# A change to a kernel

A Trainium2 kernel in Tile. Each change is traced through the code before it is run; then its result is given, and at the end why.

## The inputs

From the reference program:

~~~python
D_MODEL = 1024
BATCH = 1
SEQ = 256
DEPTH = 2
HEAD_DIM = D_MODEL // 16
A_HEADS = 4
B_HEADS = 4
C_HEADS = 8
C_KV_HEADS = 2
DIFF_DK = HEAD_DIM // 2
DIFF_DV = HEAD_DIM
CMP_LEN = 32
CMP_STRIDE = 16
CMP_HIDDEN = 2 * HEAD_DIM
SLC_BLOCK = 64
SLC_TOPN = 16
NSA_WINDOW = 512
SWA_WINDOW = 128
QBLK = 128
N_EXPERTS = 8
TOP_K = 2
D_FF_EXPERT = 7 * D_MODEL // 2
D_FF_DENSE = 2816
MOE_BLK = 256
PLE_DIM = 256
LN_EPS = 1e-5
NEG_INF = -1e30
FORCE_SCORE = 1e9
DN_ALPHA = (2 * DEPTH) ** 0.25
DN_BETA = (8 * DEPTH) ** -0.25
N_DENSE = (DEPTH + 1) // 2
N_MOE = DEPTH // 2
PROJ_SIZES = (A_HEADS * HEAD_DIM, 6 * HEAD_DIM, 3 * A_HEADS,
              B_HEADS * 2 * DIFF_DK, B_HEADS * 2 * DIFF_DK, B_HEADS * DIFF_DV,
              C_HEADS * HEAD_DIM, C_KV_HEADS * HEAD_DIM, C_KV_HEADS * HEAD_DIM)
N_PROJ = sum(PROJ_SIZES)
kernel_name = 'hybrid_nsa_diff_swa_moe_deepnorm'
_drawn_inputs = setup_inputs
def setup_inputs(seed: int = 0) -> dict:
    key = jax.random.key(seed)
    keys = iter(jax.random.split(key, 32))
    def nrm(shape, scale):
        return jax.random.normal(next(keys), shape, jnp.float32) * scale
    D = D_MODEL
    return {
        'x': nrm((BATCH, SEQ, D), 1.0),
        'p': nrm((DEPTH, BATCH, SEQ, PLE_DIM), 1.0),
        'w_in': nrm((DEPTH, D, N_PROJ), D ** -0.5),
        'cmp_pos': nrm((DEPTH, 2, CMP_LEN, HEAD_DIM), 0.1),
        'cmp_w1': nrm((DEPTH, 2, CMP_LEN * HEAD_DIM, CMP_HIDDEN), (CMP_LEN * HEAD_DIM) ** -0.5),
        'cmp_w2': nrm((DEPTH, 2, CMP_HIDDEN, HEAD_DIM), CMP_HIDDEN ** -0.5),
        'diff_lambda': nrm((DEPTH, 4, DIFF_DK), 0.1),
        'diff_subln': 1.0 + nrm((DEPTH, DIFF_DV), 0.1),
        'sinks': nrm((DEPTH, C_HEADS), 1.0),
        'w_out': nrm((DEPTH, D, D), D ** -0.5 * DN_BETA),
        'ln1_g': 1.0 + nrm((DEPTH, D), 0.1),
        'ln1_b': nrm((DEPTH, D), 0.02),
        'ffn_w_gate': nrm((N_DENSE, D, D_FF_DENSE), D ** -0.5),
        'ffn_w_up': nrm((N_DENSE, D, D_FF_DENSE), D ** -0.5),
        'ffn_w_down': nrm((N_DENSE, D_FF_DENSE, D), D_FF_DENSE ** -0.5 * DN_BETA),
        'moe_router': nrm((N_MOE, D, N_EXPERTS), D ** -0.5),
        'moe_w_gate': nrm((N_MOE, N_EXPERTS, D, D_FF_EXPERT), D ** -0.5),
        'moe_w_up': nrm((N_MOE, N_EXPERTS, D, D_FF_EXPERT), D ** -0.5),
        'moe_w_down': nrm((N_MOE, N_EXPERTS, D_FF_EXPERT, D), D_FF_EXPERT ** -0.5 * DN_BETA),
        'ln2_g': 1.0 + nrm((DEPTH, D), 0.1),
        'ln2_b': nrm((DEPTH, D), 0.02),
        'ple_gate': nrm((DEPTH, D, D), D ** -0.5),
        'ple_proj': nrm((DEPTH, PLE_DIM, D), PLE_DIM ** -0.5 * DN_BETA),
        'ln3_g': 1.0 + nrm((DEPTH, D), 0.1),
        'ln3_b': nrm((DEPTH, D), 0.02),
    }
def setup_inputs(seed=0):
    import zlib
    import numpy as np
    out = dict(_drawn_inputs(seed))
    spreads = {}
    factors = {'cmp_pos': 4.46, 'diff_lambda': 4.611}
    for name, (base, spread) in spreads.items():
        noise = np.random.default_rng([zlib.crc32(name.encode()), seed]).standard_normal(out[name].shape)
        drawn = base * np.exp(spread * noise) if base else spread * noise
        out[name] = __import__('jax').numpy.asarray(drawn.astype(out[name].dtype))
    for name, factor in factors.items():
        out[name] = (out[name] * factor).astype(out[name].dtype)
    return out
~~~

## The kernel

This version passes the check below. Parts that the changes do not touch are left out, as marked.

~~~python
import math
from contextlib import ExitStack
import concourse.bass as bass
import concourse.tile as tile
from concourse import mybir
from concourse._compat import with_exitstack
F32 = mybir.dt.float32
F32R = mybir.dt.float32r
BF16 = mybir.dt.bfloat16
I32 = mybir.dt.int32
AF = mybir.ActivationFunctionType
OP = mybir.AluOpType
AX = mybir.AxisListType
DEPTH, T, D, P = 2, 256, 1024, 128
NB = T // P
KD = D // P
HD = 64
N_PROJ = 2188
D_FFN, D_EXP, N_EXP, PLE = 2816, 3584, 8, 256
N_CMP = 15
ALPHA = (2 * DEPTH) ** 0.25
EPS = 1e-5
BIG = 1e30
_S = [2.0 ** (-8.0 * i / 16) for i in range(1, 17)]
SLOPES_C, SLOPES_A, SLOPES_B = _S[:8], _S[8::2], _S[9::2]
GELU = 2.0 * math.sqrt(2.0 / math.pi)
def dram(t, offset, ap):
    return bass.AP(tensor=t.tensor, offset=t.offset + offset, ap=ap)
@with_exitstack
def tile_decoder_trunk(
    ctx: ExitStack, tc: tile.TileContext,
    x, p, w_in, cmp_pos, cmp_w1, cmp_w2, diff_lambda, diff_subln, sinks, w_out, ln1_g, ln1_b,
    ffn_w_gate, ffn_w_up, ffn_w_down, moe_router, moe_w_gate, moe_w_up, moe_w_down, ln2_g, ln2_b,
    ple_gate, ple_proj, ln3_g, ln3_b, out,
):
    nc = tc.nc
    const = ctx.enter_context(tc.tile_pool(name="const", bufs=1))
    ring = ctx.enter_context(tc.tile_pool(name="ring", bufs=5))
    spl = ctx.enter_context(tc.tile_pool(name="spl", bufs=1))
    act = ctx.enter_context(tc.tile_pool(name="act", bufs=1))
    small = ctx.enter_context(tc.tile_pool(name="small", bufs=6))
    psum = ctx.enter_context(tc.tile_pool(name="psum", bufs=1, space=bass.MemoryType.PSUM))
    phase = {}
    def open_phase(name):
        st = ExitStack()
        phase["pool"] = st.enter_context(tc.tile_pool(name=name, bufs=1))
        return st
    def ph(shape, tag, dt=F32, bufs=1):
        return phase["pool"].tile(list(shape), dt, name=tag, tag=tag, bufs=bufs)
    def x_tile():
        return act.tile([P, D], F32, name="x", tag="x", bufs=4)
    def mbank(shape, dt=F32):
        return psum.tile(shape, dt, name="m", tag="m", bufs=4)
    def abank(shape, dt=F32):
        return psum.tile(shape, dt, name="a", tag="a", bufs=4)
    def raw(parts, width):
        t = ring.tile([P, 2048], F32, name="raw", tag="raw")
        for dst, src in parts:
            nc.sync.dma_start(dst(t[:, :width]), src)
        return t[:, :width]
    def split_tiles():
        return (spl.tile([P, 2048], F32R, name="hi", tag="hi", bufs=3),
                spl.tile([P, 2048], F32R, name="lo", tag="lo", bufs=2))
    def split(hi, lo, src):
        nc.scalar.copy(hi, src)
        nc.vector.tensor_sub(lo, src, hi.bitcast(F32))
    def load_split(parts, width):
        t = raw(parts, width)
        hi, lo = split_tiles()
        split(hi[:, :width], lo[:, :width], t)
        return hi, lo
    def mm3(o, lh, ll, rh, rl, start, stop):
        nc.tensor.matmul(o, lh, rh, start=start, stop=False)
        nc.tensor.matmul(o, ll, rh, start=False, stop=False)
        nc.tensor.matmul(o, lh, rl, start=False, stop=stop)
    def w2k(shape=(P, 512), dt=F32):
        return ph(shape, "w2", dt, bufs=6)
    xt = []
# ... lines 79 to 82 left out
    ip = const.tile([P, P], F32, name="ip", tag="ip")
    nc.gpsimd.iota(ip, pattern=[[1, P]], base=0, channel_multiplier=-1, allow_small_or_imprecise_dtypes=True)
    ident = const.tile([P, P], F32, name="ident", tag="ident")
    nc.vector.tensor_scalar(ident, ip, 0.0, None, op0=OP.is_equal)
    identb = const.tile([P, P], BF16, name="identb", tag="identb")
    nc.vector.tensor_copy(identb, ident)
    swap = const.tile([P, P], F32, name="swap", tag="swap")
    nc.vector.tensor_copy(swap[:, :HD], ident[:, HD:])
    nc.vector.tensor_copy(swap[:, HD:], ident[:, :HD])
    before = const.tile([P, P], BF16, name="before", tag="before")
    nc.vector.tensor_scalar(before, ip, 0.0, None, op0=OP.is_gt)
    ones_b = const.tile([P, P], BF16, name="ones_b", tag="ones_b")
    nc.vector.memset(ones_b, 1.0)
    neg_half = const.tile([P, 4], F32, name="neg_half", tag="neg_half")
    nc.vector.memset(neg_half, -0.5)
    NA, NBB, NCC = 0, 4, 8
    dcmp = const.tile([P, NB, N_CMP], F32, name="dcmp", tag="dcmp")
    nc.gpsimd.iota(dcmp, pattern=[[P, NB], [-16, N_CMP]], base=-31, channel_multiplier=1,
                   allow_small_or_imprecise_dtypes=True)
    mcmp = const.tile([P, NB, N_CMP], F32, name="mcmp", tag="mcmp")
    nc.vector.tensor_scalar(mcmp, dcmp, 0.0, BIG, op0=OP.is_lt, op1=OP.mult)
    nbcmp = const.tile([P, NB, 4, N_CMP], F32, name="nbcmp", tag="nbcmp")
    for h in range(4):
        nc.vector.scalar_tensor_tensor(nbcmp[:, :, h, :], dcmp, SLOPES_A[h], mcmp, op0=OP.mult, op1=OP.add)
    any_cmp = const.tile([P, NB], F32, name="any_cmp", tag="any_cmp")
    nc.vector.tensor_scalar(any_cmp, dcmp[:, :, 0], 0.0, None, op0=OP.is_ge)
    hblk = const.tile([P, 4], F32, name="hblk", tag="hblk")
    nc.gpsimd.iota(hblk, pattern=[[-N_CMP, 4]], base=0, channel_multiplier=1, allow_small_or_imprecise_dtypes=True)
    hblk2 = const.tile([P, 4], F32, name="hblk2", tag="hblk2")
    nc.vector.tensor_scalar(hblk2, hblk, float(N_CMP), None, op0=OP.is_lt)
    nc.vector.scalar_tensor_tensor(hblk, hblk, 0.0, hblk2, op0=OP.is_ge, op1=OP.mult)
    slot_i = const.tile([P, P], F32, name="slot_i", tag="slot_i")
    nc.gpsimd.iota(slot_i, pattern=[[1, P]], base=0, channel_multiplier=0, allow_small_or_imprecise_dtypes=True)
    tie = const.tile([P, N_EXP, N_EXP], F32, name="tie", tag="tie")
# ... lines 117 to 119 left out
    kcb = const.tile([P, 2, N_CMP], F32, name="kcb", tag="kcb")
    nc.vector.memset(kcb, 0.0)
    dl = const.tile([P, DEPTH, 2, 2, 32], F32, name="dl", tag="dl")
    sk = const.tile([P, DEPTH, 8], F32, name="sk", tag="sk")
    sub = const.tile([P, DEPTH, HD], F32, name="sub", tag="sub")
    pos = const.tile([HD, P], F32, name="pos", tag="pos")
    cw2 = const.tile([P, DEPTH, 2, P], F32, name="cw2", tag="cw2")
    rout = const.tile([P, KD, N_EXP], F32, name="rout", tag="rout")
    def load_small():
        nc.sync.dma_start(dl.rearrange("p a b c d -> p (a b c d)"), dram(diff_lambda, 0, [[0, P], [1, DEPTH * 128]]))
        nc.sync.dma_start(sk.rearrange("p a b -> p (a b)"), dram(sinks, 0, [[0, P], [1, DEPTH * 8]]))
        nc.sync.dma_start(sub.rearrange("p a b -> p (a b)"), dram(diff_subln, 0, [[0, P], [1, DEPTH * HD]]))
        nc.sync.dma_start(pos, dram(cmp_pos, 0, [[P, HD], [1, P]]))
        for s in range(2):
            nc.sync.dma_start(cw2[:, :, :, s * HD:(s + 1) * HD], cmp_w2.rearrange("l j k n -> k l j n"))
        nc.sync.dma_start(rout, moe_router[0].rearrange("(k p) e -> p k e", p=P))
    nlam = const.tile([P, DEPTH], F32, name="nlam", tag="nlam")
    nsk = const.tile([P, DEPTH, 8], F32, name="nsk", tag="nsk")
    posT = const.tile([P, HD], F32, name="posT", tag="posT")
    def prep_small():
        pr = small.tile([P, DEPTH, 2, 32], F32, name="pr", tag="pr", bufs=1)
        nc.vector.tensor_mul(pr, dl[:, :, :, 0, :], dl[:, :, :, 1, :])
        sm = small.tile([P, DEPTH, 2], F32, name="sm", tag="sm", bufs=1)
        nc.vector.tensor_reduce(sm, pr, axis=AX.X, op=OP.add)
        em = small.tile([P, DEPTH, 2], F32, name="em", tag="em", bufs=1)
# ... lines 145 to 154 left out
    def to_T(src, want_f, hl=True):
        xf = ph([P, KD, P], "xf", bufs=2) if want_f else None
        xh = act.tile([P, KD, P], F32R, name="xh", tag="xh", bufs=3) if hl else None
        xl = act.tile([P, KD, P], F32R, name="xl", tag="xl", bufs=3) if hl else None
        for g in range(2):
            t = mbank([P, 4, P])
            for k in range(4):
                c = (4 * g + k) * P
                nc.tensor.transpose(t[:, k, :], src[:, c:c + P], ident)
            s = slice(4 * g, 4 * g + 4)
            if want_f:
                nc.vector.tensor_copy(xf[:, s], t)
            if hl:
                split(xh[:, s], xl[:, s], t)
        return xf, xh, xl
    def layer_norm(y, mean_sum, g, bb):
        st = small.tile([P, 6], F32, name="st", tag="st")
        nc.vector.tensor_scalar(st[:, 0:1], mean_sum[:, 0:1], mean_sum[:, 1:2], -1.0 / D, op0=OP.add, op1=OP.mult)
        z = x_tile()
        nc.scalar.activation(z, y, AF.Square, bias=st[:, 0:1], accum_out=st[:, 1:2])
        nc.vector.scalar_tensor_tensor(y, y, st[:, 0:1], g, op0=OP.add, op1=OP.mult)
        nc.vector.tensor_scalar(st[:, 2:3], st[:, 1:2], 1.0 / D, EPS, op0=OP.mult, op1=OP.add)
        nc.gpsimd.tensor_tensor(st[:, 3:4], st[:, 2:3], neg_half[:, 0:1], op=OP.pow)
        for n in range(2):
            s = slice(512 * n, 512 * n + 512)
            nc.vector.scalar_tensor_tensor(z[:, s], y[:, s], st[:, 3:4], bb[:, s], op0=OP.mult, op1=OP.add)
        return z
    def load_ln(g, bb, i):
        t = act.tile([P, 2, D], F32, name="lnp", tag="lnp", bufs=1)
        nc.sync.dma_start(t[:, 0, :], dram(g, i * D, [[0, P], [1, D]]))
        nc.sync.dma_start(t[:, 1, :], dram(bb, i * D, [[0, P], [1, D]]))
        return t
    def res_ln(xb, acc, lnp):
        y = x_tile()
        ms = small.tile([P, 2], F32, name="ms", tag="ms")
        for n in range(2):
            s = slice(512 * n, 512 * n + 512)
            nc.vector.scalar_tensor_tensor(y[:, s], xb[:, s], ALPHA, acc[n], op0=OP.mult, op1=OP.add,
                                           accum_out=ms[:, n:n + 1])
        return layer_norm(y, ms, lnp[:, 0, :], lnp[:, 1, :])
    def mixers(i, xt):
        attn = open_phase(f"attn{i}")
        at = ph
        def win(c0, n):
            return w_in[i, :, c0:c0 + n].rearrange("(k p) n -> p k n", p=P)
        def wtile(segs):
            n = sum(c for _, c in segs)
            parts, o = [], 0
            for c0, c in segs:
                parts.append((lambda t, o=o, c=c, n=n: t.rearrange("p (k n) -> p k n", n=n)[:, :, o:o + c], win(c0, c)))
                o += c
            return raw(parts, KD * n).rearrange("p (k n) -> p k n", n=n)
        wKa = wtile([(256, 128), (384, 64), (512, 64)])
        wQa = wtile([(0, 256)])
        xT = [to_T(xt[b], True) for b in range(NB)]
        wVr = wtile([(448, 64), (576, 64), (2060, 128)])
        wVb = wtile([(1164, 256)])
        wg = at([P, KD, 12], "wg")
# ... lines 213 to 219 left out
        KA = at([P, 4, T], "KZ")
        nc.gpsimd.memset(KA, 0.0)
        KC = at([P, 2, T], "KC")
# ... lines 223 to 228 left out
        nc.vector.tensor_scalar(m_win, dist, float(P), BIG, op0=OP.is_ge, op1=OP.mult)
        nc.vector.tensor_add(m_win, m_win, m_causal)
        nbias = at([P, 16, T], "nbias")
        def make_bias(hs):
            for h in hs:
                s, m = ((SLOPES_A[h], m_causal) if h < 4 else (SLOPES_B[h - 4], m_causal) if h < 8
                        else (SLOPES_C[h - 8], m_win))
                nc.vector.scalar_tensor_tensor(nbias[:, h, :], dist, s, m, op0=OP.mult, op1=OP.add)
        QA = [at([P, 2, P], f"QA{b}") for b in range(NB)]
        QB = [at([P, 2, P], f"QA{b}") for b in range(NB)]
        QC = [at([P, 4, P], f"QC{b}") for b in range(NB)]
        KV = at([P, 2, T], "KV")
        V = [at([P, 512], f"V{b}") for b in range(NB)]
        gate = [at([P, 12], f"gate{b}") for b in range(NB)]
        def proj(b, o, lhs):
            for k in range(KD):
                nc.tensor.matmul(o, lhs(k), xT[b][0][:, k, :], start=(k == 0), stop=(k == KD - 1))
        mix = [(act.tile([P, KD, P], F32R, name="mh", tag="xh", bufs=3), act.tile([P, KD, P], F32R, name="ml", tag="xl", bufs=3))
# ... lines 247 to 260 left out
        BL = [at([P, 16, 16], f"BL{j}") for j in range(2)]
# ... lines 262 to 294 left out
        hrs = small.tile([16, 2, P], F32, name="hrs", tag="hrs", bufs=1)
        nc.vector.tensor_copy(hrs, hr)
        ht = abank([P, 2, 16])
        for j in range(2):
            nc.tensor.transpose(ht[:, j, :], hrs[:, j, :], ident[:16, :16])
        hs = small.tile([P, 2, 16], F32, name="hs", tag="hs", bufs=1)
        nc.vector.tensor_copy(hs, ht)
        u = small.tile([P, 2, N_CMP], F32, name="u", tag="u", bufs=1)
        nc.vector.tensor_add(u, hs[:, :, 0:15], hs[:, :, 15:16].to_broadcast([P, 2, N_CMP]))
        q = small.tile([P, 2, N_CMP], F32, name="q", tag="q", bufs=1)
# ... lines 305 to 315 left out
        u4 = small.tile([P, 4, N_CMP], F32, name="u4", tag="u4", bufs=1)
# ... lines 317 to 321 left out
        def proj_qc(b, r):
            if r == 0:
                state[f"qc{b}"] = abank([P, 4, P])
            t = state[f"qc{b}"]
            proj(b, t[:, r, :], lambda k: wQc[r // 2][:, k, (r % 2) * P:(r % 2) * P + P])
            if r == 3:
                nc.scalar.activation(QC[b], t, AF.Copy, scale=-HD ** -0.5)
        def proj_kc(b):
            t = abank([P, 2, P])
            proj(b, t[:, 0, :], lambda k: wKc[:, k, :])
            for k in range(KD):
                nc.tensor.matmul(t[:, 1, 0:12], xT[b][0][:, k, :], wg[:, k, :], start=(k == 0), stop=(k == KD - 1))
            for g in range(2):
                pr = slice(g * HD, g * HD + HD)
                nc.vector.tensor_copy(KC[pr, g, b * P:(b + 1) * P], t[pr, 0, :])
            nc.scalar.activation(gate[b], t[:, 1, 0:12], AF.Exp, scale=-1.0)
            nc.vector.tensor_scalar(gate[b], gate[b], 1.0, None, op0=OP.add)
            nc.vector.reciprocal(gate[b], gate[b])
        state = {}
# ... lines 341 to 347 left out
        class Unit:
            def __init__(self, b, maps, scores, finish, pv, keep=None, sink=None):
                self.b, self.maps, self.scores, self.finish, self.pv, self.sink = b, maps, scores, finish, pv, sink
                self.keep = keep or list(range(len(maps)))
            def exps(self):
# ... lines 353 to 355 left out
                mn = small.tile([P, 4], F32, name="mn", tag="mn")
                ls = self.ls = small.tile([P, 4], F32, name="ls", tag="ls")
# ... lines 358 to 363 left out
                if sink is not None:
                    es = self.es = small.tile([P, 4], F32, name="es", tag="es")
# ... lines 366 to 371 left out
            def norm(self):
                n, ls = len(self.maps), self.ls
                if self.sink is not None:
                    nc.vector.tensor_add(ls[:, :n], ls[:, :n], self.es[:, :n])
                nc.vector.reciprocal(ls[:, :n], ls[:, :n])
                self.finish(self.t, ls)
            def turn(self):
                b, n = self.b, len(self.keep)
                o = mbank([P, n, b + 1, P])
                for g, a in enumerate(self.keep):
                    for kb in range(b + 1):
                        nc.tensor.transpose(o[:, g, kb, :], self.t[:, a, kb * P:(kb + 1) * P], ident)
                self.r = at((P, n, b + 1, P), "r", bufs=3)
                nc.scalar.copy(self.r, o)
        def scaled(t, ls, a):
            nc.vector.tensor_scalar(t[:, a, :], t[:, a, :], ls[:, a:a + 1], None, op0=OP.mult)
        def cmp_maps(b):
            s = mbank([P, 4, N_CMP])
            for j in range(2):
                nc.tensor.matmul(s[:, 2 * j:2 * j + 2, :], QA[b][:, j, :], kcb, start=True, stop=True)
            t = small.tile([P, 4, N_CMP], F32, name="tc", tag="tc", bufs=2)
            mn = small.tile([P, 4], F32, name="mn", tag="mn")
            nc.vector.tensor_add(t, s, nbcmp[:, b])
            nc.vector.tensor_reduce(mn, t, axis=AX.X, op=OP.min)
            nc.vector.tensor_sub(t, t, mn[:, :, None].to_broadcast([P, 4, N_CMP]))
            nc.scalar.activation(t, t, AF.Exp, scale=-1.0)
            ls = small.tile([P, 4], F32, name="ls", tag="ls")
            nc.vector.tensor_reduce(ls, t, axis=AX.X, op=OP.add)
            nc.vector.reciprocal(ls, ls)
            nc.vector.scalar_tensor_tensor(ls, ls, any_cmp[:, b:b + 1], gate[b][:, 0:10:3], op0=OP.mult, op1=OP.mult)
            nc.vector.tensor_mul(t, t, ls[:, :, None].to_broadcast([P, 4, N_CMP]))
            tt = mbank([60, P])
            nc.tensor.transpose(tt, t.rearrange("p a b -> p (a b)"), ident)
            ct = small.tile([60, P], F32, name="ct", tag="ct", bufs=2)
            nc.vector.tensor_copy(ct, tt)
            state[f"ct{b}"] = ct
        def unit_a(b, j, maps):
            W, n = P * (b + 1), len(maps)
            def scores(m):
                br, h = m
                return QA[b][:, h // 2, :], KA[:, 2 * (h % 2) + br, :W], h
            def finish(t, ls):
                for o in range(0, n, 2):
                    br, h = maps[o]
                    nc.vector.tensor_mul(ls[:, o:o + 2], ls[:, o:o + 2], gate[b][:, 3 * h + 1 + br:3 * h + 5 + br:3])
                for a in range(n):
                    scaled(t, ls, a)
            def pv(r):
                if j == 0 and maps[0][0] == 0:
                    state[f"OA{b}"] = abank([P, 2, P])
                OA = state[f"OA{b}"]
# ... lines 423 to 432 left out
        def unit_c(b, g, rs):
            W = P * (b + 1)
            def finish(t, ls):
                for a in range(len(rs)):
                    scaled(t, ls, a)
            def pv(r_):
                if g == 0 and rs[0] == 0:
                    state[f"OC{b}"] = abank([P, 4, P])
                OC = state[f"OC{b}"]
                for a, r in enumerate(rs):
                    for kb in range(b + 1):
                        nc.tensor.matmul(OC[g * HD:(g + 1) * HD, r, :], V[kb][:, 384 + HD * g:448 + HD * g],
                                         r_[:, a, kb, :], start=(kb == 0), stop=(kb == b))
                if g == 1 and rs[-1] == 3:
                    split(mix[b][0][:, 4:8, :], mix[b][1][:, 4:8, :], OC)
            return Unit(b, rs, lambda r: (QC[b][:, r, :], KC[:, g, :W], 8 + 4 * g + r), finish, pv, sink=4 * g + rs[0])
        def unit_b(b, maps):
            W, n = P * (b + 1), len(maps)
            def finish(t, ls):
                nc.vector.tensor_scalar(ls[:, 1:n:2], ls[:, 1:n:2], nlam[:, i:i + 1], None, op0=OP.mult)
                for a in range(0, n, 2):
                    scaled(t, ls, a)
                    nc.vector.scalar_tensor_tensor(t[:, a, :], t[:, a + 1, :], ls[:, a + 1:a + 2], t[:, a, :],
                                                   op0=OP.mult, op1=OP.add)
            def pv(r):
                if maps[0] == 0:
                    state[f"OB{b}"] = mbank([P, 4, HD])
                OB = state[f"OB{b}"]
                for a in range(n // 2):
                    h = maps[0] // 2 + a
                    for kb in range(b + 1):
                        nc.tensor.matmul(OB[:, h, :], r[:, a, kb, :], V[kb][:, 128 + HD * h:192 + HD * h],
                                         start=(kb == 0), stop=(kb == b))
                if maps[-1] == 7:
                    finish_b(b, OB)
            return Unit(b, maps, lambda m: (QB[b][:, m // 4, :], state["KB"][:, m, :W], 4 + m // 2), finish, pv,
                        keep=list(range(0, n, 2)))
        def finish_b(b, OB):
            sq = at((P, 4, HD), "t", bufs=5)
            nc.scalar.activation(sq, OB, AF.Square)
            rs = small.tile([P, 4], F32, name="rs", tag="rs", bufs=2)
# ... lines 474 to 483 left out
        def proj_b(b, j):
            if j == 0:
                state[f"qb{b}"] = abank([P, 4, P])
            t = state[f"qb{b}"]
            w = wQb if j < 2 else wKb
            proj(b, t[:, j, :], lambda k: w[:, k, (j % 2) * P:(j % 2) * P + P])
            if j == 3:
                if "KB" not in state:
                    state["KB"] = at([P, 8, T], "KZ")
                    nc.gpsimd.memset(state["KB"], 0.0)
                nc.scalar.activation(QB[b], t[:, 0:2, :], AF.Copy, scale=-32 ** -0.5)
                for g in range(4):
                    pr = slice(32 * g, 32 * g + 32)
                    nc.vector.tensor_copy(state["KB"][pr, g:8:4, b * P:(b + 1) * P], t[pr, 2:4, :])
        acc = [[] for _ in range(NB)]
        order = (0, 2, 3, 1)
        def out_proj(g):
            v = (lambda lo_, hi_: (lambda t: t.rearrange("p (k n) -> p k n", n=D)[lo_:hi_]))
            if g < 2:
                parts = [(v(0, P), w_out[i, 256 * g:256 * g + 256, :].rearrange("(k p) n -> p k n", p=P))]
            else:
                r0 = 512 + (g - 2) * 128
                parts = [(v(s * HD, (s + 1) * HD),
                          w_out[i, r0 + 256 * s:r0 + 256 * s + 128, :].rearrange("(k p) n -> p k n", p=HD))
                         for s in range(2)]
            hi, lo = load_split(parts, 2048)
            for b in range(NB):
                if not acc[b]:
                    acc[b].extend(abank([P, 512]) for _ in range(2))
                for k in range(2):
                    c = 2 * g + k
                    for n in range(2):
                        s = slice(D * k + 512 * n, D * k + 512 * n + 512)
                        mm3(acc[b][n], mix[b][0][:, c, :], mix[b][1][:, c, :], hi[:, s], lo[:, s],
                            g == order[0] and k == 0, g == order[-1] and k == 1)
        units, fill = [], {}
        for b in range(NB):
            n = 4 // (b + 1)
# ... lines 522 to 524 left out
        for b in range(NB):
            n = 4 // (b + 1)
            units += [unit_c(b, g, list(range(o, o + n))) for g in range(2) for o in range(0, 4, n)]
        for b in range(NB):
            n = 4 // (b + 1)
            units += [unit_b(b, list(range(o, o + n))) for o in range(0, 8, n)]
        for a, (b, r) in enumerate((b, r) for b in range(NB) for r in range(4)):
            fill.setdefault(a // 2, []).append(lambda b=b, r=r: proj_qc(b, r))
        for a, (b, j) in enumerate((b, j) for b in range(NB) for j in range(4)):
            fill.setdefault(6 + a // 2, []).append(lambda b=b, j=j: proj_b(b, j))
        fill.setdefault(13, []).append(lambda: out_proj(0))
        fill.setdefault(15, []).append(lambda: out_proj(2))
        fill.setdefault(16, []).append(lambda: out_proj(3))
        cmp_maps(0)
        for a in range(len(units) + 3):
            if a < len(units):
# ... lines 541 to 543 left out
            if 0 <= a - 2 < len(units):
                units[a - 2].turn()
            if 0 <= a - 3 < len(units):
                units[a - 3].pv(units[a - 3].r)
            if a == 0:
                cmp_maps(1)
            for f in fill.get(a, []):
                f()
        lnp = load_ln(ln1_g, ln1_b, i)
        out_proj(1)
        res = [res_ln(xt[b], acc[b], lnp) for b in range(NB)]
        attn.close()
        return res
    def w_cols(w, g, c0, n=512, o=0):
        return (lambda t: t.rearrange("p (k n) -> p k n", n=512)[:, :, o:o + n],
                w[512 * g:512 * g + 512, c0:c0 + n].rearrange("(k p) n -> p k n", p=P))
    def w_rows(w, r0):
        return load_split([(lambda t: t.rearrange("p (k n) -> p k n", n=D),
                            w[r0:r0 + 256, :].rearrange("(k p) n -> p k n", p=P))], 2048)
    def up_mm(tiles, xs):
        ps = [mbank([P, 512]) for _ in xs]
        for g in range(2):
            hi, lo = load_split(tiles(g), 2048)
            for t, (xh, xl) in zip(ps, xs):
                for k in range(4):
                    s = slice(512 * k, 512 * k + 512)
                    mm3(t, xh[:, 4 * g + k, :], xl[:, 4 * g + k, :], hi[:, s], lo[:, s], g + k == 0, g == 1 and k == 3)
        return ps
    def h_T(h):
        n = h.shape[1] // P
        t = mbank([P, n, P])
        for k in range(n):
            nc.tensor.transpose(t[:, k, :], h[:, k * P:(k + 1) * P], ident)
        hh = ph([P, n, P], "hh", F32R, bufs=2)
        hl = ph([P, n, P], "hl", F32R, bufs=2)
        split(hh, hl, t)
        return hh, hl
    def down(accs, hts, w, r0, nk, first, last):
        for g in range(nk // 2):
            hi, lo = w_rows(w, r0 + 256 * g)
            for acc, (hh, hl) in zip(accs, hts):
                for k in range(2):
                    for n in range(2):
                        s = slice(D * k + 512 * n, D * k + 512 * n + 512)
                        mm3(acc[n], hh[:, 2 * g + k, :], hl[:, 2 * g + k, :], hi[:, s], lo[:, s],
                            first and g == 0 and k == 0, last and g == nk // 2 - 1 and k == 1)
    class Chunk:
        def __init__(self, xs, wg, wu, wd, c, n_ff, accs, before=None, after=None):
            self.xs, self.wg, self.wu, self.wd, self.c0 = xs, wg, wu, wd, 512 * c
            self.n = min(512, n_ff - self.c0)
            self.accs, self.first, self.last = accs, c == 0, self.c0 + 512 >= n_ff
            self.before, self.after = before, after
        def gate(self):
# ... lines 597 to 609 left out
            self.u = [t[:, 256:512] for t in ps] if self.n < 512 else None
        def up(self):
            u = self.u or up_mm(lambda g: [w_cols(self.wu, g, self.c0)], self.xs)
            for h, t in zip(self.h, u):
                nc.vector.tensor_mul(h, h, t)
        def turn(self):
            self.ht = [h_T(h) for h in self.h]
        def down(self):
            if callable(self.accs):
                self.accs = self.accs()
            down(self.accs, self.ht, self.wd, self.c0, self.n // P, self.first, self.last)
            if self.after:
                self.after()
    def run_chunks(chunks):
        prev = None
        for ch in [*chunks, None]:
            if ch:
                ch.gate()
            if prev:
                prev.turn()
            if ch:
                ch.up()
            if prev:
                prev.down()
            prev = ch
    def ffn(xt, lnp):
        fctx = open_phase("ffn")
        xT = [to_T(xt[b], False)[1:] for b in range(NB)]
        accs = [[abank([P, 512]) for _ in range(2)] for _ in range(NB)]
        run_chunks([Chunk(xT, ffn_w_gate[0], ffn_w_up[0], ffn_w_down[0], c, D_FFN, accs)
                    for c in range(-(-D_FFN // 512))])
        fctx.close()
        return [res_ln(xt[b], accs[b], lnp) for b in range(NB)]
    def moe(xt, lnp):
        wg, wu, wd = moe_w_gate[0], moe_w_up[0], moe_w_down[0]
        mctx = open_phase("moe")
        mt = ph
        L = mt([P, NB, N_EXP], "L")
        for b in range(NB):
            xf = to_T(xt[b], True, hl=False)[0]
            t = mbank([P, N_EXP])
            for k in range(KD):
                nc.tensor.matmul(t, xf[:, k, :], rout[:, k, :], start=(k == 0), stop=(k == KD - 1))
            nc.vector.tensor_copy(L[:, b, :], t)
        sel = mt([P, NB, N_EXP], "sel")
        selb = mt([P, NB, N_EXP], "selb", BF16)
        G = mt([P, NB, N_EXP], "G")
# ... lines 657 to 691 left out
        slot = mt([P, NB, N_EXP], "slot")
# ... lines 693 to 719 left out
        def gather(e):
# ... lines 721 to 723 left out
            xh = act.tile([P, KD, P], F32R, name="xh", tag="xh", bufs=3)
            xl = act.tile([P, KD, P], F32R, name="xl", tag="xl", bufs=3)
# ... lines 726 to 745 left out
        state = {0: gather(0)}
        def finish(e, acc):
            _, _, gs, ohT = state.pop(e)
            yh = mt([P, D], "xf", F32R, bufs=2)
# ... lines 750 to 759 left out
        chunks, nch = [], D_EXP // 512
        for e in range(N_EXP):
            acc = []
            def accs(acc=acc):
                if not acc:
                    acc.extend(abank([P, 512]) for _ in range(2))
                return [acc]
# ... lines 767 to 773 left out
        with tc.If(full > P):
            with tc.For_i(0, N_EXP, 1) as e:
                def rows(w, r0, n, c0, m):
                    k = n // P
                    return raw([(lambda t: t.rearrange("p (k n) -> p k n", n=m),
                                 w[bass.ds(e, 1), r0:r0 + n, c0:c0 + m].rearrange("o (k p) n -> p (o k) n", p=P))],
                               k * m).rearrange("p (k n) -> p k n", n=m)
                oh = w2k([P, NB, P])
                sl = small.tile([P, NB, 1], F32, name="sl", tag="sl", bufs=1)
                ge = small.tile([P, NB, 1], F32, name="ge", tag="ge", bufs=1)
# ... lines 784 to 798 left out
                gs = small.tile([P, 1], F32, name="gs2", tag="gs2", bufs=1)
# ... lines 800 to 839 left out
        res = [res_ln(xt[b], [f[b][:, 0:512], f[b][:, 512:1024]], lnp) for b in range(NB)]
        mctx.close()
        return res
    def ple_pre(i):
        pT = []
        for b in range(NB):
            pt = ph([P, PLE], "pt")
            nc.sync.dma_start(pt, p[i, 0, b * P:(b + 1) * P, :])
            t = mbank([P, 2, P])
            for k in range(2):
                nc.tensor.transpose(t[:, k, :], pt[:, k * P:(k + 1) * P], ident)
            pth = ph([P, 2, P], "pth", F32R, bufs=2)
            ptl = ph([P, 2, P], "ptl", F32R, bufs=2)
            split(pth, ptl, t)
            pT.append((pth, ptl))
        hi, lo = w_rows(ple_proj[i], 0)
        res = []
        for b in range(NB):
            r = ph([P, D], "pp", bufs=2)
            for n in range(2):
                t = mbank([P, 512])
                for k in range(2):
                    s = slice(D * k + 512 * n, D * k + 512 * n + 512)
                    mm3(t, pT[b][0][:, k, :], pT[b][1][:, k, :], hi[:, s], lo[:, s], k == 0, k == 1)
                nc.scalar.copy(r[:, 512 * n:512 * n + 512], t)
            res.append(r)
        return res
    def ple(i, xt, pp, lnp):
        xT = [to_T(xt[b], False) for b in range(NB)]
        acc = [[abank([P, 512]) for _ in range(2)] for _ in range(NB)]
        for g in range(4):
            hi, lo = w_rows(ple_gate[i], 256 * g)
            for b in range(NB):
                for k in range(2):
                    for n in range(2):
                        s = slice(D * k + 512 * n, D * k + 512 * n + 512)
                        mm3(acc[b][n], xT[b][1][:, 2 * g + k, :], xT[b][2][:, 2 * g + k, :], hi[:, s], lo[:, s],
                            g == 0 and k == 0, g == 3 and k == 1)
        res = []
        for b in range(NB):
            es = []
            for n in range(2):
                s = slice(512 * n, 512 * n + 512)
                t = w2k()
                nc.scalar.activation(t, acc[b][n], AF.Sigmoid)
                nc.vector.tensor_mul(t, t, pp[b][:, s])
                es.append(t)
            res.append(res_ln(xt[b], es, lnp))
        return res
    for i in range(DEPTH):
        xt = mixers(i, xt)
        lnp = load_ln(ln2_g, ln2_b, i)
        xt = ffn(xt, lnp) if i % 2 == 0 else moe(xt, lnp)
        pctx = open_phase(f"ple{i}")
        pp = ple_pre(i)
        xt = ple(i, xt, pp, load_ln(ln3_g, ln3_b, i))
        pctx.close()
    for b in range(NB):
        nc.sync.dma_start(out[0, b * P:(b + 1) * P, :], xt[b])
_INS = ['x', 'p', 'w_in', 'cmp_pos', 'cmp_w1', 'cmp_w2', 'diff_lambda', 'diff_subln', 'sinks', 'w_out', 'ln1_g',
        'ln1_b', 'ffn_w_gate', 'ffn_w_up', 'ffn_w_down', 'moe_router', 'moe_w_gate', 'moe_w_up', 'moe_w_down',
        'ln2_g', 'ln2_b', 'ple_gate', 'ple_proj', 'ln3_g', 'ln3_b']
_OUTS = [((1, 256, 1024), 'float32')]
def kernel(**inputs):
    import numpy as _np
    import concourse.bacc as _bacc
    import concourse.tile as _tile
    from concourse import mybir as _mybir
    from concourse.bass_utils import run_bass_kernel_spmd as _run
    nc = _bacc.Bacc("TRN2", target_bir_lowering=False, num_devices=1)
    arrays, args = {}, []
    for name in _INS:
        a = _np.ascontiguousarray(inputs[name])
        arrays[f"in_{name}_dram"] = a
        args.append(nc.dram_tensor(f"in_{name}_dram", a.shape, _mybir.dt.from_np(a.dtype), kind="ExternalInput").ap())
    for i, (shape, dtype) in enumerate(_OUTS):
        dt = _mybir.dt.from_np(_np.dtype(dtype))
        args.append(nc.dram_tensor(f"out_{i}_dram", shape, dt, kind="ExternalOutput").ap())
# ... lines 918 to 923 left out
~~~

## The check

Each version is built for the chip and then run in the instruction-level simulator with its race detector on. The run must end, and the outputs must be finite and agree with the reference within bounds. A version can fail by a data race, a semaphore race, a deadlock, NaN or inf, wrong values, a read of memory that it has not written, or a refusal by the build. The simulator fills memory that was never written with NaN and refuses most reads of bytes that still belong to an earlier tile. Tile gives a tile its slot at its first write; tiles of one tag take their slots in the order in which the code first writes them, while other ready work may be reordered; a deadlock over slots is found when the kernel is built.

## Change 1, to the kernel above

~~~diff
--- before.py
+++ after.py
@@ -41,9 +41,10 @@
     small = ctx.enter_context(tc.tile_pool(name="small", bufs=6))
     psum = ctx.enter_context(tc.tile_pool(name="psum", bufs=1, space=bass.MemoryType.PSUM))
     phase = {}
-    def open_phase(name):
+    def open_phase(name, **extra):
         st = ExitStack()
         phase["pool"] = st.enter_context(tc.tile_pool(name=name, bufs=1))
+        phase["extra"] = dict(raw=0, hi=0, lo=0) | extra
         return st
     def ph(shape, tag, dt=F32, bufs=1):
         return phase["pool"].tile(list(shape), dt, name=tag, tag=tag, bufs=bufs)
@@ -53,14 +54,22 @@
         return psum.tile(shape, dt, name="m", tag="m", bufs=4)
     def abank(shape, dt=F32):
         return psum.tile(shape, dt, name="a", tag="a", bufs=4)
+    base = dict(raw=5, hi=3, lo=2)
+    turn = dict(raw=0, hi=0, lo=0)
+    def rotating(pool, kind, dt):
+        more = phase["extra"][kind]
+        k = turn[kind] % (base[kind] + more)
+        turn[kind] = k + 1
+        if k < base[kind]:
+            return pool.tile([P, 2048], dt, name=kind, tag=kind, bufs=base[kind])
+        return ph([P, 2048], kind + "2", dt, more)
     def raw(parts, width):
-        t = ring.tile([P, 2048], F32, name="raw", tag="raw")
+        t = rotating(ring, "raw", F32)
         for dst, src in parts:
             nc.sync.dma_start(dst(t[:, :width]), src)
         return t[:, :width]
     def split_tiles():
-        return (spl.tile([P, 2048], F32R, name="hi", tag="hi", bufs=3),
-                spl.tile([P, 2048], F32R, name="lo", tag="lo", bufs=2))
+        return rotating(spl, "hi", F32R), rotating(spl, "lo", F32R)
     def split(hi, lo, src):
         nc.scalar.copy(hi, src)
         nc.vector.tensor_sub(lo, src, hi.bitcast(F32))
@@ -163,21 +172,16 @@
                 nc.tensor.transpose(t[:, k, :], src[:, c:c + P], ident)
             s = slice(4 * g, 4 * g + 4)
             if want_f:
-                nc.vector.tensor_copy(xf[:, s], t)
+                (nc.scalar.copy if g else nc.vector.tensor_copy)(xf[:, s], t)
             if hl:
                 split(xh[:, s], xl[:, s], t)
         return xf, xh, xl
-    def layer_norm(y, mean_sum, g, bb):
-        st = small.tile([P, 6], F32, name="st", tag="st")
-        nc.vector.tensor_scalar(st[:, 0:1], mean_sum[:, 0:1], mean_sum[:, 1:2], -1.0 / D, op0=OP.add, op1=OP.mult)
-        z = x_tile()
-        nc.scalar.activation(z, y, AF.Square, bias=st[:, 0:1], accum_out=st[:, 1:2])
-        nc.vector.scalar_tensor_tensor(y, y, st[:, 0:1], g, op0=OP.add, op1=OP.mult)
-        nc.vector.tensor_scalar(st[:, 2:3], st[:, 1:2], 1.0 / D, EPS, op0=OP.mult, op1=OP.add)
-        nc.gpsimd.tensor_tensor(st[:, 3:4], st[:, 2:3], neg_half[:, 0:1], op=OP.pow)
+    def scale_shift(y, z, st, lnp, var):
+        nc.vector.scalar_tensor_tensor(y, y, st[:, 0:1], lnp[:, 0, :], op0=OP.add, op1=OP.mult)
+        nc.gpsimd.tensor_tensor(st[:, 3:4], var, neg_half[:, 0:1], op=OP.pow)
         for n in range(2):
             s = slice(512 * n, 512 * n + 512)
-            nc.vector.scalar_tensor_tensor(z[:, s], y[:, s], st[:, 3:4], bb[:, s], op0=OP.mult, op1=OP.add)
+            nc.vector.scalar_tensor_tensor(z[:, s], y[:, s], st[:, 3:4], lnp[:, 1, s], op0=OP.mult, op1=OP.add)
         return z
     def load_ln(g, bb, i):
         t = act.tile([P, 2, D], F32, name="lnp", tag="lnp", bufs=1)
@@ -185,13 +189,26 @@
         nc.sync.dma_start(t[:, 1, :], dram(bb, i * D, [[0, P], [1, D]]))
         return t
     def res_ln(xb, acc, lnp):
-        y = x_tile()
-        ms = small.tile([P, 2], F32, name="ms", tag="ms")
+        y, z = x_tile(), x_tile()
+        st = small.tile([P, 6], F32, name="st", tag="st")
         for n in range(2):
             s = slice(512 * n, 512 * n + 512)
             nc.vector.scalar_tensor_tensor(y[:, s], xb[:, s], ALPHA, acc[n], op0=OP.mult, op1=OP.add,
-                                           accum_out=ms[:, n:n + 1])
-        return layer_norm(y, ms, lnp[:, 0, :], lnp[:, 1, :])
+                                           accum_out=st[:, 4 + n:5 + n])
+        nc.vector.tensor_scalar(st[:, 0:1], st[:, 4:5], st[:, 5:6], -1.0 / D, op0=OP.add, op1=OP.mult)
+        nc.scalar.activation(z, y, AF.Square, bias=st[:, 0:1], accum_out=st[:, 1:2])
+        nc.vector.tensor_scalar(st[:, 2:3], st[:, 1:2], 1.0 / D, EPS, op0=OP.mult, op1=OP.add)
+        return scale_shift(y, z, st, lnp, st[:, 2:3])
+    def norm_of(y, lnp):
+        z = x_tile()
+        st = small.tile([P, 6], F32, name="st", tag="st")
+        bn = small.tile([P, 2, 6], F32, name="bn", tag="bn", bufs=2)
+        for n in range(2):
+            nc.vector.bn_stats(bn[:, n, :], y[:, 512 * n:512 * n + 512])
+        nc.vector.bn_aggr(st[:, 1:3], bn)
+        nc.vector.tensor_scalar(st[:, 0:1], st[:, 1:2], -1.0, None, op0=OP.mult)
+        nc.vector.tensor_scalar(st[:, 2:3], st[:, 2:3], EPS, None, op0=OP.add)
+        return scale_shift(y, z, st, lnp, st[:, 2:3])
     def mixers(i, xt):
         attn = open_phase(f"attn{i}")
         at = ph
@@ -497,7 +514,7 @@
                     nc.vector.tensor_copy(state["KB"][pr, g:8:4, b * P:(b + 1) * P], t[pr, 2:4, :])
         acc = [[] for _ in range(NB)]
         order = (0, 2, 3, 1)
-        def out_proj(g):
+        def out_tile(g):
             v = (lambda lo_, hi_: (lambda t: t.rearrange("p (k n) -> p k n", n=D)[lo_:hi_]))
             if g < 2:
                 parts = [(v(0, P), w_out[i, 256 * g:256 * g + 256, :].rearrange("(k p) n -> p k n", p=P))]
@@ -506,16 +523,21 @@
                 parts = [(v(s * HD, (s + 1) * HD),
                           w_out[i, r0 + 256 * s:r0 + 256 * s + 128, :].rearrange("(k p) n -> p k n", p=HD))
                          for s in range(2)]
-            hi, lo = load_split(parts, 2048)
-            for b in range(NB):
-                if not acc[b]:
-                    acc[b].extend(abank([P, 512]) for _ in range(2))
+            state[f"wo{g}"] = load_split(parts, 2048)
+        def out_proj(g, b):
+            hi, lo = state[f"wo{g}"]
+            if not acc[b]:
+                acc[b].extend(abank([P, 512]) for _ in range(2))
+            for n in range(2):
                 for k in range(2):
                     c = 2 * g + k
-                    for n in range(2):
-                        s = slice(D * k + 512 * n, D * k + 512 * n + 512)
-                        mm3(acc[b][n], mix[b][0][:, c, :], mix[b][1][:, c, :], hi[:, s], lo[:, s],
-                            g == order[0] and k == 0, g == order[-1] and k == 1)
+                    s = slice(D * k + 512 * n, D * k + 512 * n + 512)
+                    mm3(acc[b][n], mix[b][0][:, c, :], mix[b][1][:, c, :], hi[:, s], lo[:, s],
+                        g == order[0] and k == 0, g == order[-1] and k == 1)
+        res = [None, None]
+        def close_block(b):
+            out_proj(1, b)
+            res[b] = res_ln(xt[b], acc[b], lnp)
         units, fill = [], {}
         for b in range(NB):
             n = 4 // (b + 1)
@@ -532,9 +554,10 @@
             fill.setdefault(a // 2, []).append(lambda b=b, r=r: proj_qc(b, r))
         for a, (b, j) in enumerate((b, j) for b in range(NB) for j in range(4)):
             fill.setdefault(6 + a // 2, []).append(lambda b=b, j=j: proj_b(b, j))
-        fill.setdefault(13, []).append(lambda: out_proj(0))
-        fill.setdefault(15, []).append(lambda: out_proj(2))
-        fill.setdefault(16, []).append(lambda: out_proj(3))
+        lnp = load_ln(ln1_g, ln1_b, i)
+        for a, g in ((12, 0), (13, 2), (14, 3)):
+            fill.setdefault(a, []).extend([lambda g=g: out_tile(g)] + [lambda g=g, b=b: out_proj(g, b) for b in range(NB)])
+        fill.setdefault(16, []).extend([lambda: out_tile(1), lambda: close_block(0)])
         cmp_maps(0)
         for a in range(len(units) + 3):
             if a < len(units):
@@ -549,9 +572,7 @@
                 cmp_maps(1)
             for f in fill.get(a, []):
                 f()
-        lnp = load_ln(ln1_g, ln1_b, i)
-        out_proj(1)
-        res = [res_ln(xt[b], acc[b], lnp) for b in range(NB)]
+        close_block(1)
         attn.close()
         return res
     def w_cols(w, g, c0, n=512, o=0):
@@ -632,14 +653,106 @@
             if prev:
                 prev.down()
             prev = ch
-    def ffn(xt, lnp):
-        fctx = open_phase("ffn")
-        xT = [to_T(xt[b], False)[1:] for b in range(NB)]
-        accs = [[abank([P, 512]) for _ in range(2)] for _ in range(NB)]
-        run_chunks([Chunk(xT, ffn_w_gate[0], ffn_w_up[0], ffn_w_down[0], c, D_FFN, accs)
-                    for c in range(-(-D_FFN // 512))])
+    def lagged(gens, lag):
+        live, n = list(gens), 0
+        while any(live):
+            for b, g in enumerate(live):
+                if g and n >= b * lag:
+                    try:
+                        next(g)
+                    except StopIteration:
+                        live[b] = None
+            n += 1
+    class Shared:
+        def __init__(self):
+            self.made = {}
+        def get(self, key, make):
+            if key not in self.made:
+                self.made[key] = make()
+            return self.made[key]
+    def ffn_stream(b, x, xs, accs, tiles):
+        wg, wu, wd = ffn_w_gate[0], ffn_w_up[0], ffn_w_down[0]
+        xh, xl = xs
+        nch = -(-D_FFN // 512)
+        def up(kind, c, t):
+            for g in range(2):
+                def make():
+                    if 512 * c + 512 <= D_FFN:
+                        return load_split([w_cols(wg if kind == "g" else wu, g, 512 * c)], 2048)
+                    return load_split([w_cols(wg, g, 512 * c, 256, 0), w_cols(wu, g, 512 * c, 256, 256)], 2048)
+                hi, lo = tiles.get((kind, c, g), make)
+                for k in range(4):
+                    s = slice(512 * k, 512 * k + 512)
+                    mm3(t, xh[:, 4 * g + k, :], xl[:, 4 * g + k, :], hi[:, s], lo[:, s], g + k == 0, g == 1 and k == 3)
+                if g == 0:
+                    yield
+        h = None
+        for c in range(nch + 1):
+            if c < nch:
+                n = min(512, D_FFN - 512 * c)
+                t = mbank([P, 512])
+                yield from up("g", c, t)
+                h_new = w2k((P, n))
+                nc.scalar.activation(h_new, t[:, :n], AF.Silu)
+                yield
+            if h is not None:
+                ht = h_T(h)
+            if c < nch:
+                if n == 512:
+                    t = mbank([P, 512])
+                    yield from up("u", c, t)
+                    nc.vector.tensor_mul(h_new, h_new, t)
+                    yield
+                else:
+                    nc.vector.tensor_mul(h_new, h_new, t[:, 256:512])
+            if h is not None:
+                nk = h.shape[1] // P
+                for g in range(nk // 2):
+                    hi, lo = tiles.get(("d", c - 1, g), lambda: w_rows(wd, 512 * (c - 1) + 256 * g))
+                    for n_ in range(2):
+                        for k in range(2):
+                            s = slice(D * k + 512 * n_, D * k + 512 * n_ + 512)
+                            mm3(accs[n_], ht[0][:, 2 * g + k, :], ht[1][:, 2 * g + k, :], hi[:, s], lo[:, s],
+                                c == 1 and g + k == 0, c == nch and g == nk // 2 - 1 and k == 1)
+                    yield
+            h = h_new
+    def ple_stream(i, b, x, xs, pp, tiles, lnp, res):
+        accs = [abank([P, 512]) for _ in range(2)]
+        for g in range(4):
+            hi, lo = tiles.get(("p", g), lambda: w_rows(ple_gate[i], 256 * g))
+            for n in range(2):
+                for k in range(2):
+                    s = slice(D * k + 512 * n, D * k + 512 * n + 512)
+                    mm3(accs[n], xs[0][:, 2 * g + k, :], xs[1][:, 2 * g + k, :], hi[:, s], lo[:, s],
+                        g == 0 and k == 0, g == 3 and k == 1)
+            if g < 3:
+                yield
+        es = []
+        for n in range(2):
+            t = w2k()
+            nc.scalar.activation(t, accs[n], AF.Sigmoid)
+            nc.vector.tensor_mul(t, t, pp[b][:, 512 * n:512 * n + 512])
+            es.append(t)
+        res[b] = res_ln(x, es, lnp())
+    def ffn_ple(i, xt):
+        fctx = open_phase(f"ffn{i}", hi=2, lo=2)
+        lnp2, lnp3 = load_ln(ln2_g, ln2_b, i), []
+        tiles, pp, res = Shared(), [], [None, None]
+        def ln3():
+            if not lnp3:
+                lnp3.append(load_ln(ln3_g, ln3_b, i))
+            return lnp3[0]
+        def stream(b):
+            x = xt[b]
+            accs = [abank([P, 512]) for _ in range(2)]
+            yield from ffn_stream(b, x, to_T(x, False)[1:], accs, tiles)
+            if not pp:
+                pp.extend(ple_pre(i))
+            x = res_ln(x, accs, lnp2)
+            yield from ple_stream(i, b, x, to_T(x, False)[1:], pp, tiles, ln3, res)
+        lagged([stream(b) for b in range(NB)], 2)
         fctx.close()
-        return [res_ln(xt[b], accs[b], lnp) for b in range(NB)]
+        return res
     def moe(xt, lnp):
         wg, wu, wd = moe_w_gate[0], moe_w_up[0], moe_w_down[0]
         mctx = open_phase("moe")
@@ -888,12 +1001,14 @@
         return res
     for i in range(DEPTH):
         xt = mixers(i, xt)
-        lnp = load_ln(ln2_g, ln2_b, i)
-        xt = ffn(xt, lnp) if i % 2 == 0 else moe(xt, lnp)
-        pctx = open_phase(f"ple{i}")
-        pp = ple_pre(i)
-        xt = ple(i, xt, pp, load_ln(ln3_g, ln3_b, i))
-        pctx.close()
+        if i % 2 == 0:
+            xt = ffn_ple(i, xt)
+        else:
+            xt = moe(xt, load_ln(ln2_g, ln2_b, i))
+            pctx = open_phase(f"ple{i}")
+            pp = ple_pre(i)
+            xt = ple(i, xt, pp, load_ln(ln3_g, ln3_b, i))
+            pctx.close()
     for b in range(NB):
         nc.sync.dma_start(out[0, b * P:(b + 1) * P, :], xt[b])
 _INS = ['x', 'p', 'w_in', 'cmp_pos', 'cmp_w1', 'cmp_w2', 'diff_lambda', 'diff_subln', 'sinks', 'w_out', 'ln1_g',
~~~

### Trace

1. The hunks, in diff order.
- `open_phase`: stores `phase["extra"]`, the counts of extra raw, hi and lo slots.
- `rotating`: raw, hi and lo come from the base tags (5, 3, 2 slots) or from the phase tags `hi2` and `lo2`.
- `to_T`: the second `xf` copy out of PSUM moves to `nc.scalar.copy`.
- `layer_norm` becomes `scale_shift`. `res_ln` takes `y, z` together and puts the sums into `st[:, 4:6]`. `norm_of` is added and never called.
- `out_proj` splits into `out_tile(g)` and `out_proj(g, b)`; `close_block` is new. This touches tags `hi`, `lo`, PSUM tag `a` and `mix`.
- `fill`: output projections move from steps 13, 15, 16 to 12, 13, 14. Group 1 and `res_ln` of block 0 move to step 16. `load_ln` (tag `lnp`, 1 slot) moves ahead of the unit loop.
- After the loop only `close_block(1)` remains.
- `ffn` is replaced by `lagged`, `Shared`, `ffn_stream`, `ple_stream`, `ffn_ple`: tags `a`, `m`, `w2`, `hh`, `hl`, `xh`, `xl`, `x`, `lnp`, `hi2`, `lo2`.
- Main loop: layer 0 calls `ffn_ple`.

2. Unit indices. The lines that add the A units are left out, so their count is taken from the printed ones. With `n = 4 // (b + 1)`, C gives 2 units for b=0 and 4 for b=1. B gives `range(0, 8, 4)` = 2 and `range(0, 8, 2)` = 4. `unit_a(b, j, maps)` with 2 branches × 4 heads = 8 maps gives 2 + 4 in the same way. So A is 0–5, C is 6–11 (b=0: 6, 7; b=1: 8–11), B is 12–17, and the loop runs a = 0..20.
Cross-check with the fill constants: `proj_qc` at steps 0–3 precedes unit 6. `proj_b` at 6 + a // 2 = 6..9 precedes unit 12. The old `out_proj(2)` at 15 followed the last C `pv` at 11 + 3 = 14. All three agree with the count.

3. `pv` of unit u is traced at a = u + 3, and `fill` runs after it in the same trip. Does `out_proj(0, b)` at step 12 find `mix[b][:, 0:2]` written? The last A unit, 5, has its `pv` at a = 8. The writing line is left out; by the count it lies four steps earlier.

4. Step 13 runs `out_tile(2)`, `out_proj(2, 0)`, `out_proj(2, 1)`. With g = 2, `c = 2 * g + k` is 4 and 5, so `mm3` reads `mix[b][0][:, 4:6, :]` and `mix[b][1][:, 4:6, :]`. The printed writer is in `unit_c.pv`:
`if g == 1 and rs[-1] == 3: split(mix[b][0][:, 4:8, :], mix[b][1][:, 4:8, :], OC)`.
For b=0 that is unit 7 (g=1, rs=0..3), `pv` at a = 10: written before the read.
For b=1 the units are 8 (g=0, rs 0,1), 9 (g=0, rs 2,3), 10 (g=1, rs 0,1), 11 (g=1, rs 2,3). Only unit 11 meets the condition, with `pv` at a = 14. At a = 13 only `units[10].pv` has been traced. So `out_proj(2, 1)` reads chunks 4 and 5 of `mix[1]` one step before `split` writes them. Tile draws its dependencies from trace order: the later `split` is ordered after these matmuls, not before.

5. What do those bytes hold? `mix[1]` are tiles of tags `xh` and `xl`, 3 slots each. Earlier in layer 0, `xT = [to_T(xt[b], True) ...]` runs with `hl=True` and fills two slots whole. `mix[0]` is first written before `mix[1]` and takes the third slot. `mix[1]` then takes a slot released by an `xT` tile, and so far holds only its A chunks 0:2. Chunks 4:6 still belong to the earlier `xh`/`xl` tile, and the simulator refuses such a read. Had the slot been fresh, the bytes would be NaN, from an equally unwritten read. This is certain on every schedule, in layer 0.

6. Step 14, `out_proj(3, 1)`, reads chunks 6 and 7 after `units[11].pv` of the same trip: written. Step 16, `close_block(0)`, reads `mix[0][:, 2:4]`. Unit 13 holds maps 4..7, so `finish_b(0, OB)` comes at a = 16, ahead of the fill. Its writing lines are left out.

7. Does a build deadlock come earlier, over PSUM tag `a` (4 slots)? At step 12 `acc[0]` takes two banks and `acc[1]` wants two. `OC1` was first written at a = 11 and is held until the `split` at a = 14. `qb1` was released at 9 and `OC0` at 10. So `acc[1][0]` gets the fourth bank and `acc[1][1]` waits for `OC1`.
`OC1` needs `pv` of units 10 and 11, with `turn` through tag `m`; none of that needs tag `a`. The scheduler may reorder this ready work ahead of the waiting matmuls.
`lo` has 2 slots: `wo0` is held until the `acc[1][1]` matmuls run, `wo2` takes the second, `wo3` waits. No C unit loads weights, so `OC1` completes and the chain unwinds. The order of the matmuls accumulating into `acc[1][1]` does not feed back into `OC1`. One edge remains: the `split` of step 14 follows the early reads of `mix[1][:, 4:6]` as write-after-read. The n=1 reads write `acc[1][1]`, which has no slot until `OC1` is released, and `OC1` is released only after that `split` reads it.

8. That last edge overturns the closing of step 7. The cycle: `split(mix[1][:, 4:8], OC1)` waits for the matmuls of `out_proj(2, 1)` with n=1, which read `mix[1][:, 4:6]`. Those wait for a bank for `acc[1][1]`. The four banks are `acc[0][0]`, `acc[0][1]`, `acc[1][0]` and `OC1`. Can another bank come free? `acc[0]` is released by `close_block(0)`, which needs `wo3` and `wo1`. `wo3` needs a `lo` slot: `lo` of `wo0` and of `wo2` are both still to be read by matmuls into `acc[1][1]`. The attention phase has `extra` lo = 0, so `rotating` always returns tag `lo` with 2 slots. `acc[1][0]` is held to `close_block(1)`. No bank is ever released: a deadlock over slots.

9. `rotating`: with more = 0, k stays below base and behaves as before. In `ffn0` two more `hi2` and two more `lo2` tiles cost 32 KiB a partition. The total cannot be formed from the printed lines, so a refusal for space stays possible.

10. `res_ln`: `st[:, 4:6]` is written by `accum_out` before it is read; `y` is written before `z`. ScalarE reads PSUM legally in `to_T`. In `ffn_stream`, `first` is c == 1, g + k == 0 for each bank and the last chunk has nk = 2. At c = nch, `h = h_new` is harmless. These parts are reached only after the attention of layer 0.

11. Weighing. Two faults share one cause, the move of group 2 to step 13. The unwritten read of step 5 would be met in the simulator. The slot cycle of step 8 is found when the kernel is built, so it comes first, and it holds on every schedule: tag `a` is first written in code order, `OC1` before `acc[0]` and `acc[1]`. It rests on the A count of step 2. The forecast is a deadlock, with the unwritten read second and lack of space third.

Verdict before the run: it deadlocks (chance of passing: 3 in 100).

### Result

The version deadlocked.

~~~text
DeadlockException: Deadlock detected!
Tile lnp_1413 (needed by I-1414, InstDMACopy from kernel.py::188) is waiting for a slot of tag 'lnp' (without tag= or offset=, a tile's tag is its name) of pool 'act' (bufs=1); all of that tag's slots are held by lnp_528.
Tile lo_1215 (needed by I-1217, InstTensorTensor from kernel.py::75) is waiting for a slot of tag 'lo' (without tag= or offset=, a tile's tag is its name) of pool 'spl' (bufs=2); all of that tag's slots are held by lo_1089, lo_1157.
Tile hi_1301 (needed by I-1303, InstTensorCopy from kernel.py::74) is waiting for a slot of tag 'hi' (without tag= or offset=, a tile's tag is its name) of pool 'spl' (bufs=3); all of that tag's slots are held by hi_1088, hi_1156, hi_1214.
Tile a_1107 (needed by I-1114, InstMatmult from kernel.py::82) is waiting for a slot of tag 'a' (without tag= or offset=, a tile's tag is its name) of pool 'psum' (bufs=4); all of that tag's slots are held by a_1050, a_1092, a_1093, a_1106.
Tile pt_2584 (needed by I-2585, InstDMACopy from kernel.py::960) is waiting for a slot of tag 'pt' (without tag= or offset=, a tile's tag is its name) of pool 'ffn0' (bufs=1); all of that tag's slots are held by pt_2575.
Tile raw_1588 (needed by I-1589, InstDMACopy from kernel.py::69) is waiting for a slot of tag 'raw' (without tag= or offset=, a tile's tag is its name) of pool 'ring' (bufs=5); all of that tag's slots are held by raw_1211, raw_1299, raw_1474, raw_1523, raw_1557.
If the tiles on a line above must be live at the same time, raise bufs= for their tag or give some of them another tag.
  line 1033, in kernel: with _tile.TileContext(nc) as tc:
~~~

## Trying a fix

Step 8 found this cycle: `a_1107` is `acc[1][1]`, blocked by `OC1` (`a_1050`) and `acc` banks `a_1092`, `a_1093`, `a_1106`; `lo_1089` and `lo_1157` belong to groups 0 and 2. A repair must trace group 2 after `units[11].pv`, which also cures step 5's unwritten read.

~~~diff
--- before.py
+++ after.py
@@ -556,5 +556,5 @@
             fill.setdefault(6 + a // 2, []).append(lambda b=b, j=j: proj_b(b, j))
         lnp = load_ln(ln1_g, ln1_b, i)
-        for a, g in ((12, 0), (13, 2), (14, 3)):
+        for a, g in ((12, 0), (14, 2), (15, 3)):
             fill.setdefault(a, []).extend([lambda g=g: out_tile(g)] + [lambda g=g, b=b: out_proj(g, b) for b in range(NB)])
         fill.setdefault(16, []).extend([lambda: out_tile(1), lambda: close_block(0)])
~~~

At step 14 the `split` of `OC1` is traced before group 2, so it waits for none of those matmuls, frees its bank for `acc[1][1]`, and chunks 4:6 are written. Group 0 may still wait for `OC1` harmlessly. The new feed-forward streams were hidden until now: four `a` banks, four `lo` slots and the single `lnp` slot suffice by count, since block 1 uses `lnp2` before `ln3()` loads. Left-out lines and space remain the risk. Chance of passing: 85 in 100.

The patched version passed the check.

The run confirms that the reordered table builds and agrees with the reference; the patched version was not run on a chip. The patch cures the fault. "A repair must trace group 2 after `units[11].pv`" is too wide: of group 2 only `out_proj(2, 1)` reads `mix[1]`, so by the code block 0 could stay at step 13. Group 3 at 14 already followed that `pv`, so its delay to 15 was not tested as needed. Both groups give up one step of the change.

## Why change 1 failed

The rule comes from the check's slot rule and the code: a tile waits while all slots of its tag are held, and the build deadlocks where no holder can be released. Before the change, `acc[1]` was also asked for at step 13 with `OC1` live, but `out_proj(2)` stood at 15, so the `split` waited on no matmul into `acc[1][1]`.

On a chip. The build stops while the instructions are being ordered, so no program exists and nothing reaches a chip.

The trace in hindsight. Step 8 decided it, building on step 4. Step 7 was false in "the chain unwinds", as step 8 corrected. Step 10 was false in its last sentence: `to_T(xt[b], True)` runs at the start of `mixers`, and `res_ln` runs inside it through `close_block`, so of the parts named there only `ffn_stream` comes wholly after the attention. Steps 2 and 3 rested on left-out lines for the six A units. Steps 5 and 6 rested on left-out writers of `mix`, and the slot history in step 5 was inferred. The second fault, the early read of `mix[1]` chunks 4 and 5, was never reached in a run, and the patched version does not have it. The patched version keeps the 32 KiB of `hi2` and `lo2`, which settles the space doubt of step 9.

To carry over. When a consumer is moved earlier in a hand-scheduled step table, find the step at which each slice it reads is written, block by block. If the read is now traced before the write, check whether the reader also needs a slot that only the delayed writer's source tile can release.
